# A change to a kernel

A Trainium2 kernel in raw Bass. Each change is traced through the code before it is run; then its result is given, and at the end why.

## The inputs

From the reference program:

~~~python
D_MODEL = 1024
BATCH = 1
SEQ = 1024
DEPTH = 1
EPS = 1e-6
MEM_LEN = 256
SSM_WIDTH = D_MODEL // 2
SSM_GROUP = 16
SSM_GROUPS = SSM_WIDTH // SSM_GROUP
SSM_STATE = 64
SGU_WIDTH = D_MODEL // 2
SGU_HEADS = 4
SGU_HEAD_DIM = SGU_WIDTH // SGU_HEADS
CHUNK = 128
XA_HEADS = 4
XA_HEAD_DIM = 128
XA_WIDTH = XA_HEADS * XA_HEAD_DIM
N_BRANCHES = 3
BRANCH_WIDTH = 512
IN_COLS = SSM_WIDTH + 2 * SGU_WIDTH + XA_WIDTH
N_GROUPS = 8
EXPERTS_PER_GROUP = 8
N_EXPERTS = N_GROUPS * EXPERTS_PER_GROUP
TOP_K = 2
D_FF_EXPERT = D_MODEL // 2
MOE_BLOCK = 128
kernel_name = "hybrid_s5_gmlp_memxattn_hmoe"
~~~

The reference program's inputs, by name, type and shape:

~~~text
x: float32 [1, 1024, 1024]
mem: float32 [1, 256, 1024]
g_mix: float32 [1, 1024]
g_mem: float32 [1, 1024]
w_in: float32 [1, 1024, 2048]
w_gate: float32 [1, 1024, 3072]
b_gate: float32 [1, 3072]
lam_re: float32 [1, 32, 64]
lam_im: float32 [1, 32, 64]
log_dt: float32 [1, 32]
b_re: float32 [1, 32, 64, 16]
b_im: float32 [1, 32, 64, 16]
c_re: float32 [1, 32, 16, 64]
c_im: float32 [1, 32, 16, 64]
d_skip: float32 [1, 512]
w_glu: float32 [1, 512, 1024]
b_glu: float32 [1, 1024]
g_sgu: float32 [1, 512]
w_spatial: float32 [1, 4, 128, 128]
b_spatial: float32 [1, 4, 128]
w_kv: float32 [1, 1024, 1024]
w_branch: float32 [1, 3, 512, 1024]
w_out: float32 [1, 1024, 1024]
g_ffn: float32 [1, 1024]
w_group: float32 [1, 1024, 8]
b_group: float32 [1, 8]
w_router: float32 [1, 1024, 64]
b_router: float32 [1, 64]
w1: float32 [1, 64, 1024, 512]
w3: float32 [1, 64, 1024, 512]
w2: float32 [1, 64, 512, 1024]
g_final: float32 [1024]
~~~

## The kernel

This version passes the check below. Parts that the changes do not touch are left out, as marked.

~~~python
from contextlib import ExitStack
import math
import concourse.bass as bass
from concourse import mybir
F32 = mybir.dt.float32
I32 = mybir.dt.int32
U32 = mybir.dt.uint32
ALU = mybir.AluOpType
ACT = mybir.ActivationFunctionType
AX = mybir.AxisListType
P = 128
D = 1024
KD = D // P
T = 1024
NT = T // P
HALF = 512
MEM = 256
NM = MEM // P
W = 512
KW = W // P
HEADS = 4
G = 32
GH = 16
NP_ = 64
PAIRS = G // 2
STEP = 8
CH = T // STEP
QUADS = 4
QP = PAIRS // QUADS
NG, PER = 8, 8
E = NG * PER
FF = 512
CAP = 64
SLOTS = 3
TURNS = -(-E // SLOTS)
UNITS = E + 2 * T // CAP
SLOT_UNITS = TURNS + 2 * T // CAP
ROUTES = E + NG
EPS = 1e-6
N_SSM, N_BIAS = 18, 6
UP_INC = 16 * 2
ANG, SIN, COS = 14, 30, 32
ROUND = 1.5 * 2 ** 23
TURN_MID = 0.0019350051879882812
TURN_LOW = 2 * math.pi - 6.28125 - TURN_MID
QK_SCALE = 128 ** -0.5
def bc(ap, axis, n):
    x = ap.unsqueeze(axis)
    shape = list(x.shape)
    shape[axis] = n
    return x.broadcast_to(shape)
class Steps:
    def __init__(self, eng, sem):
        self.eng, self.sem, self.base, self.n = eng, sem, 0, 0
    def __call__(self, ins):
        ins.then_inc(self.sem, 1)
        self.n += 1
        self.eng.wait_ge(self.sem, self.base + self.n)
    def enter(self, i, per):
        self.kept = self.base + self.n
        self.base, self.n = self.kept + i * per, 0
    def leave(self, turns, per):
        assert self.n == per, (self.n, per)
        self.base, self.n = self.kept + turns * per, 0
def program(nc, x, mem, g_mix, g_mem, w_in, w_gate, b_gate, lam_re, lam_im, log_dt, b_re, b_im,
# ... lines 66 to 68 left out
    with ctx:
        def sb(name, shape, dt=F32):
            return ctx.enter_context(nc.sbuf_tensor(name, shape, dt))
        def sem(name):
            return ctx.enter_context(nc.semaphore(name))
        act_bank = [ctx.enter_context(nc.psum_tensor(f"act_bank{i}", [P, 512], F32)) for i in range(4)]
        dve_bank = [ctx.enter_context(nc.psum_tensor(f"dve_bank{i}", [P, 512], F32)) for i in range(4)]
# ... lines 76 to 78 left out
        unit = {n: sb(f"unit{n}", [P, 4096]) for n in (4, 7, 10)}
# ... lines 80 to 82 left out
        rows_in = [rows_store[:, D * s:D * (s + 1)] for s in range(2)]
        rows_norm = [rows_store[:, D * s:D * (s + 1)] for s in (2, 3)]
        gain_a = sb("gain_a", [P, D])
        gain_b = sb("gain_b", [P, D])
        lane_row = sb("lane_row", [P, W])
        spatialT = sb("spatialT", [P, HEADS, P])
        ident = sb("ident", [P, P])
# ... lines 90 to 104 left out
        y_row = sb("y_row", [P, 2, NT], I32)
        choice_w = sb("choice_w", [P, 2, NT])
        spans = sb("spans", [1, 3, SLOTS * TURNS], I32)
        unit_tokens = sb("unit_tokens", [CAP, UNITS], I32)
        gather_idx = [sb(f"gather_idx{s}", [CAP, 1], I32) for s in range(SLOTS)]
        nT = norm_store[:, :].rearrange("p (k t) -> p k t", k=KD)
        nT_phase = norm_store[:, :].rearrange("p (k c s) -> p k s c", k=KD, s=STEP)
        h_rows = norm_store[:, :].rearrange("p (i d) -> p i d", i=NT)
        x_rows = mid_store[:, :].rearrange("p (i d) -> p i d", i=NT)
        XC = mid_store[:, 0:4096].rearrange("c (g n) -> c g n", g=G)
        XC_phase = mid_store[:, 0:4096].rearrange("c (g s h) -> c s g h", g=G, s=STEP)
        YC_phase = mid_store[:, 4096:8192].rearrange("c (s w) -> c s w", s=STEP)
        YC = mid_store[:, 4096:8192].rearrange("c (s g j h) -> c g j s h", s=STEP, j=PAIRS, g=2)
        CO = [unit[n][:, 0:PAIRS * 9 * GH].rearrange("p (j t h) -> p j t h", j=PAIRS, t=9) for n in (4, 9)]
# ... lines 119 to 133 left out
        KT = unit[10][0:GH, :].rearrange("h (g t) -> h g t", g=G)
        prep_tmp = unit[10][:, :]
        UT = [unit[10][:, 1024 * s:1024 * (s + 1)].rearrange("p (g c) -> p g c", g=2 * QP) for s in range(2)]
# ... lines 137 to 141 left out
        def tiles(n, k):
            return unit[n][:, :].rearrange("p (k n) -> p k n", k=k)
# ... lines 144 to 162 left out
        xfT = [unit[9][:, 1024 * s:1024 * (s + 1)].rearrange("p (k t) -> p k t", k=KD) for s in range(2)]
# ... lines 164 to 169 left out
        before = unit[10][:, 2560:2560 + (NT + 1) * E].rearrange("p (i e) -> p i e", i=NT + 1)
        lower = unit[10][:, 3136:3264]
        ones = unit[10][:, 3264:3392]
        iota_e = unit[10][:, 3392:3456]
        small = unit[10][:, 3456:3456 + 640]
        exp_out = unit[9][:, 3264:3336]
        cap_steps = small[:, 464:479]
        exp_in = small[:, 546:618]
        spatial_raw = mid_store[:, 0:512].rearrange("t (h s) -> t h s", h=HEADS)
        square_x = [b[:, :] for b in rows_norm]
        square_dump = rows_norm[0][:, 0:HALF]
        cmp_store = unit[9][:, 0:2048]
        w13 = [b[:, :].rearrange("p (w k n) -> p w k n", w=2, k=KD) for b in (pair[5], mid_store, pair[8])]
        w2s = [tiles(n, 4) for n in (7, 4, 10)]
        xg = [rows_in[0], rows_in[1], rows_norm[0]]
        xT = gain_a[:, 0:512].rearrange("p (k t) -> p k t", k=KD)
        silu_g = gain_a[:, 512:768]
        hid = gain_a[:, 768:1024]
        hidT = rows_norm[1][:, 0:256].rearrange("p (j t) -> p j t", j=2)
        y_rows = [rows_norm[1][:, 512:1024], lane_row[:, :], spatialT[:, :, :].rearrange("p h t -> p (h t)")]
        y_pick = [[unit[4 + 2 * s + c][:, 0:D] for c in range(2)] for s in range(2)]
        mix_out = [unit[8 + s][:, 0:D] for s in range(2)]
        square_out = [unit[8 + s][:, D:2 * D] for s in range(2)]
        xf_dram = nc.dram_tensor("xf_rows", [T, D], F32, kind="Internal").ap()
        table_dram = nc.dram_tensor("unit_token_table", [CAP * UNITS, 1], I32, kind="Internal").ap()
        table_rows = table_dram.rearrange("(p n) a -> p (n a)", p=CAP)
        y_dram = nc.dram_tensor("unit_results", [UNITS * CAP, D], F32, kind="Internal").ap()
        act_filled, act_drained = sem("act_filled"), sem("act_drained")
        dve_filled, dve_drained = sem("dve_filled"), sem("dve_drained")
        act_step, dve_step, pool_step = sem("act_step"), sem("dve_step"), sem("pool_step")
        consts_made, masks_made = sem("consts_made"), sem("masks_made")
# ... lines 201 to 205 left out
        gains_loaded, ssm_loaded, bias_loaded = sem("gains_loaded"), sem("ssm_loaded"), sem("bias_loaded")
        gain_loaded = {n: sem(f"gain_{n}_loaded") for n in ("mem", "ffn", "final", "spatial")}
        spatial_loaded, spatial_masked = sem("spatial_loaded"), sem("spatial_masked")
        idx_copied = [sem(f"idx_copied{s}") for s in range(SLOTS)]
        w_loaded = {n: sem(f"w_{n}_loaded") for n in
                    ("ssm", "glu", "k", "vm", "q", "v", "u", "out_lo", "out_hi", "route")}
        gate_loaded = [sem(f"gate_loaded{s}") for s in range(2)]
# ... lines 213 to 221 left out
        merged, xf_made, xf_stored = sem("merged"), sem("xf_made"), [sem(f"xf_stored{s}") for s in range(2)]
        table_cleared, routed, table_filled, tokens_loaded = (
            sem("table_cleared"), sem("routed"), sem("table_filled"), sem("tokens_loaded"))
        group_max, group_sum, hot_made = sem("group_max"), sem("group_sum"), sem("hot_made")
        up_loaded = [sem(f"up_loaded{s}") for s in range(SLOTS)]
        down_loaded = [sem(f"down_loaded{s}") for s in range(SLOTS)]
        per_slot = {n: [sem(f"{n}{s}") for s in range(SLOTS)] for n in
                    ("tok_gathered", "tok_turned", "xT_ready", "gu_ready", "silu_ready", "hid_ready",
                     "hid_turned", "hidT_ready", "y_ready", "y_drained", "y_stored")}
        picked = [sem(f"picked{s}") for s in range(2)]
        pick_used, out_root, out_made = sem("pick_used"), sem("out_root"), sem("out_made")
        out_stored = [sem(f"out_stored{s}") for s in range(2)]
        act_jobs, dve_jobs = {}, {}
        def plan(jobs, name, n):
            jobs[name] = sum(c for _, c in jobs.values()), n
# ... lines 237 to 246 left out
        def job(jobs, name, i=0):
            return jobs[name][0] + i
        def jobs_end(jobs, name):
            return jobs[name][0] + jobs[name][1]
        def out_job(i):
            return job(dve_jobs, "out", 3 * i - 1 if i else 0)
        def logits_job(i):
            return job(dve_jobs, "out", 3 * i + 4 if i < NT - 1 else 3 * i + 2)
        last_of = [max(e for e in range(E) if e % SLOTS == s) for s in range(SLOTS)]
        def each_unit(eng, body, numbered=False):
            def one(e, s, t):
                at = bass.ds(e, 1)
                first = eng.value_load(spans[0:1, 0, at], min_val=0, max_val=SLOT_UNITS)
                end = eng.value_load(spans[0:1, 1, at], min_val=0, max_val=SLOT_UNITS)
                if numbered:
                    shift = eng.value_load(spans[0:1, 2, at], min_val=0, max_val=UNITS)
                with eng.Fori(first, end) as c:
                    if numbered:
                        t = nc.s_assert_within(c + shift, 0, UNITS - 1, skip_runtime_bounds_check_because=(
                            "the units of all experts are at most UNITS"))
                    body(c, s, t)
            with eng.Fori(0, E // SLOTS) as t:
                for s in range(SLOTS):
                    one(t * SLOTS + s, s, t)
            for e in range(E // SLOTS * SLOTS, E):
                one(e, e % SLOTS, e // SLOTS)
# ... lines 273 to 278 left out
            def columns(w, a, n):
                return w[:, a:a + n].rearrange("(k p) n -> p k n", p=P)
# ... lines 281 to 329 left out
            def gate_weights(m, s):
                for i in range(3):
                    sp.dma_start(w_gate_s[s][:, :, i], m(gate_cols)[i]).then_inc(gate_loaded[s], 16)
            def branch_weights(m, s):
                for i in range(3):
                    sp.dma_start(w_br_s[s][:, i], m(branch_cols)[i]).then_inc(gate_loaded[s], 16)
# ... lines 336 to 347 left out
                    def tile_m(a):
                        return a[bass.ds(2 * t + s, 1)].rearrange("m i p k c -> (m i) p k c")
# ... lines 350 to 355 left out
            def expert_up(w_up, s, halves=(0, 1)):
                for z in halves:
                    sp.dma_start(w13[s][:, z].rearrange("p k n -> p (k n)"),
                                 w_up[z].rearrange("e (p k) n -> p (e k n)", p=P)).then_inc(up_loaded[s], 16)
            def expert_down(w_down, s):
                sp.dma_start(w2s[s], w_down.rearrange("e (k p) n -> p (e k) n", p=P)).then_inc(down_loaded[s], 16)
            def expert(at):
                return (w1[0][at], w3[0][at]), w2[0][at]
# ... lines 364 to 387 left out
            def refill(e, s):
                first = sp.value_load(spans[0:1, 0, bass.ds(e, 1)], min_val=0, max_val=SLOT_UNITS)
                up, down = expert(bass.ds(e, 1))
                sp.wait_ge(per_slot["gu_ready"][s], first)
                expert_up(up, s)
                sp.wait_ge(per_slot["y_ready"][s], first)
                expert_down(down, s)
# ... lines 395 to 406 left out
        def _(pool):
# ... lines 408 to 416 left out
            for z in range(2):
                rows = (E + z * (UNITS - E) // 2) * CAP
                for n in range(2):
                    a = rows + n * 4 * P
                    pool.dma_start(y_dram[a:a + 4 * P].rearrange("(p b) d -> p (b d)", p=P), unit[6][:, :]
                                   ).then_inc(results_cleared, 16)
            nc.gpsimd.iota(token_id[:, :], [[P, NT]], base=0, channel_multiplier=1).then_inc(masks_made, 1)
            step(nc.gpsimd.memset(unit_tokens[:, :], 0))
            pool.dma_start(table_rows, unit_tokens[:, :]).then_inc(table_cleared, 16)
            def complex_mul(o, x, y, tmp):
                for dst, a, b, op in ((tmp[0], x[0], y[0], ALU.mult), (tmp[1], x[1], y[1], ALU.mult),
                                      (tmp[2], x[0], y[1], ALU.mult), (tmp[3], x[1], y[0], ALU.mult),
                                      (o[0], tmp[0], tmp[1], ALU.subtract), (o[1], tmp[2], tmp[3], ALU.add)):
                    step(nc.gpsimd.tensor_tensor(dst, a, b, op))
# ... lines 431 to 433 left out
            def double_phases(have):
                for a in range(0, have, 32):
                    n = min(32, have - a)
                    complex_mul([phase[r][:, :, have + a:have + a + n] for r in range(2)],
                                [phase[r][:, :, have - 1:have].broadcast_to([P, PAIRS, n]) for r in range(2)],
                                [phase[r][:, :, a:a + n] for r in range(2)],
                                [b[:, 0:PAIRS * n].rearrange("p (j c) -> p j c", j=PAIRS) for b in phase_tmp])
# ... lines 441 to 471 left out
            with pool.Fori(0, KD // 2) as t:
                for s in range(2):
                    pool.wait_ge(act_drained, t * 12 + (job(act_jobs, "gates", 6 * s + 6) - 12))
                    nc.gpsimd.tensor_copy(gate_bias_now[:, s], gate_bias[:, :, bass.ds(2 * t + s, 1)].rearrange(
                        "p i m -> p (i m)")).then_inc(gate_bias_picked, 1)
            pool.wait_ge(dve_filled, jobs_end(dve_jobs, "branches"))
            step(nc.gpsimd.memset(ones, 1.0))
            nc.gpsimd.affine_select(out=lower, in_=ones, compare_op=ALU.is_gt, fill=0.0, base=0,
                                    pattern=[[1, P]], channel_multiplier=-1).then_inc(masks_made, 1)
            nc.gpsimd.iota(iota_e, [[1, E]], base=0, channel_multiplier=0,
                           allow_small_or_imprecise_dtypes=True).then_inc(masks_made, 1)
            nc.gpsimd.iota(cap_steps, [[CAP, 15]], base=CAP, channel_multiplier=0,
                           allow_small_or_imprecise_dtypes=True).then_inc(masks_made, 1)
            pool.wait_ge(routed, 1)
            pool.wait_ge(table_cleared, 16)
            pool.wait_ge(masks_made, 1)
            for c in range(2):
                for i in range(NT):
                    pool.indirect_dma_start(
                        table_dram, bass.IndirectOffsetOnAxis(ap=table_row[:, c, i:i + 1], axis=0),
                        token_id[:, i:i + 1], None).then_inc(table_filled, 16)
            pool.wait_ge(table_filled, 16 * 2 * NT)
            pool.dma_start(unit_tokens[:, :], table_rows).then_inc(tokens_loaded, 16)
            for s in range(2):
                pool.wait_ge(xf_stored[s], 16 * NT // 2)
            pool.wait_ge(act_filled, jobs_end(act_jobs, "xfT"))
            def gather(c, s, u):
                pool.wait_ge(per_slot["tok_turned"][s], c + 1)
                pool.wait_ge(tokens_loaded, 16)
                nc.gpsimd.tensor_copy(gather_idx[s][:, :], unit_tokens[:, bass.ds(u, 1)]
                                      ).then_inc(idx_copied[s], 1)
                pool.wait_ge(idx_copied[s], c + 1)
                pool.nop(nofuse=True)
                pool.indirect_dma_start(xg[s][0:CAP, :], None, xf_dram,
                                        bass.IndirectOffsetOnAxis(ap=gather_idx[s][:, 0:1], axis=0)
                                        ).then_inc(per_slot["tok_gathered"][s], 16)
            each_unit(pool, gather, numbered=True)
            ends = [pool.value_load(spans[0:1, 1, e:e + 1], min_val=0, max_val=SLOT_UNITS) for e in last_of]
            for s in range(SLOTS):
                pool.wait_ge(per_slot["y_stored"][s], ends[s] * 32 + 32)
            pool.nop(nofuse=True)
            for i in range(NT):
                s = i % 2
# ... lines 515 to 521 left out
        def _(pe):
            def act_bank_for(n):
                if n >= 4:
                    pe.wait_ge(act_drained, n - 3)
                return act_bank[n % 4]
            def dve_bank_for(n):
                if n >= 4:
                    pe.wait_ge(dve_drained, n - 3)
                return dve_bank[n % 4]
            def accumulate(out_, pairs, first=True):
                for n, (stationary, moving) in enumerate(pairs):
                    ins = nc.tensor.matmul(out_, stationary, moving, start=first and n == 0,
                                           stop=n == len(pairs) - 1)
                return ins
            def turn(bank, blocks, rows=P):
                for n, block_ in enumerate(blocks):
                    ins = nc.tensor.transpose(bank[:, n * rows:(n + 1) * rows], block_, ident[0:rows, 0:rows])
                return ins
# ... lines 540 to 645 left out
            def scores(i):
                for n in range(2):
                    bank = act_bank_for(job(act_jobs, "scores", 2 * i + n))
                    for h in range(2):
                        ins = nc.tensor.matmul(bank[:, h * MEM:(h + 1) * MEM], qT[:, 2 * n + h, i * P:(i + 1) * P],
                                               kT[:, 2 * n + h], start=True, stop=True)
                    ins.then_inc(act_filled, 1)
# ... lines 653 to 711 left out
            def project(i):
                for z in range(2):
                    bank = dve_bank_for(out_job(i) + z)
                    ins = accumulate(bank[:, :], [(mergedT[:, k, i * P:(i + 1) * P],
                                                   w_out_s[k // 4][:, k % 4, z * HALF:(z + 1) * HALF]) for k in range(KD)])
                    ins.then_inc(dve_filled, 1)
            project(0)
            for i in range(NT):
# ... lines 720 to 722 left out
                for n in range(2):
                    bank = act_bank_for(job(act_jobs, "xfT", 2 * i + n))
                    ins = turn(bank, [rows_norm[i % 2][:, k * P:(k + 1) * P] for k in range(4 * n, 4 * n + 4)])
                    ins.then_inc(act_filled, 1)
                pe.wait_ge(act_drained, job(act_jobs, "xfT", 2 * i + 2))
                bank = dve_bank_for(logits_job(i))
                ins = accumulate(bank[:, 0:ROUTES], [(xfT[i % 2][:, k], w_route[:, k]) for k in range(KD)])
                ins.then_inc(dve_filled, 1)
            pe.wait_ge(hot_made, 1)
            pe.wait_ge(masks_made, 4)
            for n, stationary in enumerate((lower, ones)):
                bank = dve_bank_for(job(dve_jobs, "rank", n))
                nc.tensor.matmul(bank[:, :], stationary, both.rearrange("p i e -> p (i e)"), start=True, stop=True
                                 ).then_inc(dve_filled, 1)
            pe.wait_ge(dve_drained, jobs_end(dve_jobs, "rank"))
            pe.wait_ge(routed, 1)
            for s in range(SLOTS):
                pe.sem_inc(per_slot["tok_turned"][s], 1)
            def work(c, s, t):
                pe.wait_ge(per_slot["tok_gathered"][s], (c + 1) * 16)
                pe.nop(nofuse=True)
                turn_to = dve_bank[0]
                for k in range(KD):
                    ins = nc.tensor.transpose(turn_to[:, k * CAP:(k + 1) * CAP], xg[s][0:CAP, k * P:(k + 1) * P],
                                              ident[0:CAP, 0:CAP])
                ins.then_inc(per_slot["tok_turned"][s], 1)
                pe.wait_ge(per_slot["xT_ready"][s], c + 1)
                pe.wait_ge(up_loaded[s], (t + 1) * UP_INC)
                for k in range(KD):
                    for h in range(2):
                        ins = nc.tensor.matmul(
                            act_bank[0][h * CAP:(h + 1) * CAP, :].rearrange("t (w n) -> t w n", w=2), xT[:, k],
                            w13[s][:, :, k, h * FF // 2:(h + 1) * FF // 2], start=k == 0, stop=k == KD - 1)
                ins.then_inc(per_slot["gu_ready"][s], 1)
                pe.wait_ge(per_slot["hid_ready"][s], c + 1)
                turn(dve_bank[1], [hid[:, j * P:(j + 1) * P] for j in range(2)]
                     ).then_inc(per_slot["hid_turned"][s], 1)
                pe.wait_ge(per_slot["hidT_ready"][s], c + 1)
                pe.wait_ge(down_loaded[s], (t + 1) * 16)
                pe.wait_ge(per_slot["y_drained"][s], c + 1)
                for n in range(4):
                    h, j = n // 2, n % 2
                    for z in range(2):
                        ins = nc.tensor.matmul(act_bank[1 + s][z * CAP:(z + 1) * CAP, :],
                                               hidT[:, j, h * CAP:(h + 1) * CAP],
                                               w2s[s][:, n, z * HALF:(z + 1) * HALF], start=n == 0, stop=n == 3)
                ins.then_inc(per_slot["y_ready"][s], 1)
            each_unit(pe, work)
        @block.scalar
        def _(act):
            step = Steps(act, act_step)
            act.dma_start(gain_a[:, :], bc(g_mix[0], 0, P)).then_inc(gains_loaded, 16)
            act.wait_ge(consts_made, 3)
            def drained(ins):
                ins.then_inc(act_drained, 1)
            def mean_root(src, dump, s, width=D):
                step(nc.scalar.activation(dump, src, ACT.Square, scale=width ** -0.5,
                                          accum_out=meansq[:, s:s + 1]))
                nc.scalar.activation(root[:, s:s + 1], meansq[:, s:s + 1], ACT.Sqrt, bias=consts[:, 0:1]
                                     ).then_inc(root_made[s], 1)
            def drain(name, i, dst, func=ACT.Copy, width=512, shape=None, bias=None):
                n = job(act_jobs, name, i)
                act.wait_ge(act_filled, n + 1)
                src = act_bank[n % 4][:, 0:width]
                if shape:
                    src = src.rearrange(shape[0], **shape[1])
                kw = {"bias": bias} if bias is not None else {}
                ins = nc.scalar.activation(dst, src, func, **kw)
                drained(ins)
                return ins
# ... lines 793 to 892 left out
            act.wait_ge(routed, 1)
            for s in range(SLOTS):
                act.sem_inc(per_slot["y_drained"][s], 1)
                act.sem_inc(per_slot["y_stored"][s], 32)
            def unit_work(c, s, u):
                act.wait_ge(per_slot["gu_ready"][s], c + 1)
                nc.scalar.activation(silu_g, act_bank[0][:, 0:256], ACT.Silu).then_inc(per_slot["silu_ready"][s], 1)
                act.wait_ge(per_slot["y_ready"][s], c + 1)
                act.wait_ge(per_slot["y_stored"][s], c * 32 + 32)
                nc.scalar.activation(y_rows[s], act_bank[1 + s][:, :], ACT.Copy).then_inc(per_slot["y_drained"][s], 1)
                act.wait_ge(per_slot["y_drained"][s], c + 2)
                for z in range(2):
                    act.dma_start(y_dram[bass.ds(u * CAP, CAP), z * HALF:(z + 1) * HALF],
                                  y_rows[s][z * CAP:(z + 1) * CAP]).then_inc(per_slot["y_stored"][s], 16)
            each_unit(act, unit_work, numbered=True)
            for i in range(NT):
                s = i % 2
                act.wait_ge(pick_used, i + 1)
# ... lines 911 to 917 left out
        def _(dve):
            v = nc.vector
            step = Steps(dve, dve_step)
            def inverse_root(a, b):
                at = slice(a, b)
                step(v.tensor_scalar(var[:, at], meansq[:, at], EPS, None, ALU.add))
                step(v.reciprocal(rstd[:, at], root[:, at]))
                step(v.tensor_tensor(var[:, at], var[:, at], rstd[:, at], ALU.mult))
                step(v.tensor_tensor(var[:, at], var[:, at], rstd[:, at], ALU.mult))
                step(v.tensor_scalar(var[:, at], var[:, at], -0.5, 1.5, ALU.mult, ALU.add))
                step(v.tensor_tensor(rstd[:, at], rstd[:, at], var[:, at], ALU.mult))
            def norm(dst, src, s, gain):
                return v.scalar_tensor_tensor(out=dst, in0=src, scalar=rstd[:, s:s + 1], in1=gain,
                                              op0=ALU.mult, op1=ALU.mult)
            dve.wait_ge(gains_loaded, 16)
            def drain(name, i, emit):
                n = job(dve_jobs, name, i)
                dve.wait_ge(dve_filled, n + 1)
                return emit(dve_bank[n % 4]).then_inc(dve_drained, 1)
# ... lines 937 to 944 left out
            def L(n, m=1):
                return lam_v[:, n] if m == 1 else lam_v[:, n:n + m]
            def tt(o, a, b, op):
                step(v.tensor_tensor(o, a, b, op))
            def ts(o, a, s1, op0, s2=None, op1=None):
                step(v.tensor_scalar(o, a, s1, s2, op0, op1) if op1 is not None else v.tensor_scalar(o, a, s1, None, op0))
            def mac(o, a, s, b, op0=ALU.mult, op1=ALU.add):
                step(v.scalar_tensor_tensor(out=o, in0=a, scalar=s, in1=b, op0=op0, op1=op1))
# ... lines 953 to 1005 left out
            def complex_mul(o, a, b, tmp, conj_a=False):
                tt(tmp[0], a[0], b[0], ALU.mult)
                tt(tmp[1], a[1], b[1], ALU.mult)
                tt(tmp[2], a[0], b[1], ALU.mult)
                tt(tmp[3], a[1], b[0], ALU.mult)
                tt(o[0], tmp[0], tmp[1], ALU.add if conj_a else ALU.subtract)
                tt(o[1], tmp[2], tmp[3], ALU.subtract if conj_a else ALU.add)
            def lane_tmp(n, shape):
                size = math.prod(shape[1:])
                names = "abcd"[:len(shape) - 1]
                flat = prep_tmp[:, n * 1024:n * 1024 + size]
                return flat.rearrange(f"p ({' '.join(names)}) -> p {' '.join(names)}",
                                      **{k: s for k, s in zip(names, shape[1:])})
# ... lines 1019 to 1121 left out
            def maxima(i):
                b = i % 2
                for n in range(2):
                    k = job(act_jobs, "scores", 2 * i + n)
                    dve.wait_ge(act_filled, k + 1)
                    step(v.tensor_reduce(soft[:, b, 2, 2 * n:2 * n + 2],
                                         act_bank[k % 4][:, :].rearrange("p (h m) -> p h m", h=2), AX.X, ALU.max))
                v.tensor_scalar(soft[:, b, 0], soft[:, b, 2], -QK_SCALE, None, ALU.mult).then_inc(max_made, 1)
                dve.wait_ge(max_made, i + 1)
# ... lines 1131 to 1179 left out
            def residual(i):
                s = i % 2
                dve.wait_ge(x_loaded[s], 16 * (2 + i // 2))
                for z in range(2):
                    n = out_job(i) + z
                    dve.wait_ge(dve_filled, n + 1)
                    cols = slice(z * HALF, (z + 1) * HALF)
                    v.tensor_tensor(h_rows[:, i, cols], dve_bank[n % 4][:, :], rows_in[s][:, cols], ALU.add
                                    ).then_inc(dve_drained, 1)
            residual(0)
            for i in range(NT):
# ... lines 1191 to 1193 left out
                norm(rows_norm[s].rearrange("p (k q) -> p k q", k=KD), h_rows[:, i].rearrange("p (q k) -> p k q", k=KD),
                     s, gain_a[:, :].rearrange("p (q k) -> p k q", k=KD)).then_inc(xf_made, 1)
                if i + 1 < NT:
                    residual(i + 1)
                n = logits_job(i)
                dve.wait_ge(dve_filled, n + 1)
                v.tensor_tensor(logits[:, i], dve_bank[n % 4][:, 0:ROUTES], route_bias[:, :], ALU.add
                                ).then_inc(dve_drained, 1)
            dve.wait_ge(dve_drained, logits_job(NT - 1) + 1)
            dve.wait_ge(masks_made, 4)
            def S(n, m=1):
                a = small[:, NT * n:NT * (n + m)]
                return a
            def first_index(dst, values, top, iota, tmp):
                n = values.shape[2]
                tt(tmp, values, bc(top, 2, n), ALU.is_lt)
                step(v.scalar_tensor_tensor(out=tmp, in0=tmp, scalar=1000.0, in1=bc(iota, 1, NT),
                                            op0=ALU.mult, op1=ALU.add))
                step(v.tensor_reduce(dst, tmp, AX.X, ALU.min))
# ... lines 1213 to 1241 left out
            dve.wait_ge(dve_drained, b + 1)
            n_units, ends, first_unit, all_ends = (small[:, 200 + 66 * n:266 + 66 * n] for n in range(4))
            step(v.memset(n_units, 0.0))
            over = cmp_store[:, 0:E * 15].rearrange("p (e k) -> p e k", k=15)
            tt(over, bc(before[:, NT], 2, 15), bc(cap_steps, 1, E), ALU.is_gt)
            step(v.tensor_reduce(n_units[:, 0:E], over, AX.X, ALU.add))
            ts(n_units[:, 0:E], n_units[:, 0:E], 1.0, ALU.add)
            for s in range(SLOTS):
                step(v.tensor_tensor_scan(ends[:, s:66:SLOTS], ones[:, 0:TURNS], n_units[:, s:66:SLOTS], 0.0,
                                          ALU.mult, ALU.add))
# ... lines 1252 to 1264 left out
                step(v.tensor_reduce(pos[:, c], pick, AX.X, ALU.add))
                tt(pick, hot[c], bc(unit_base[:, 0:E], 1, NT), ALU.mult)
                step(v.tensor_reduce(base[:, c], pick, AX.X, ALU.add))
            over = cmp_store[:, 0:2 * NT * 15].rearrange("p (n k) -> p n k", k=15)
            tt(over, bc(small[:, 128:144], 2, 15), bc(cap_steps, 1, 2 * NT), ALU.is_ge)
            step(v.tensor_reduce(small[:, 160:176], over, AX.X, ALU.add))
            mac(res, blk, float(-CAP), pos)
            mac(res, res, float(UNITS), base)
            tt(res, res, blk, ALU.add)
            step(v.tensor_copy(table_row[:, :, :], res))
            mac(res, base, float(CAP), pos)
# ... lines 1276 to 1280 left out
            step(v.reciprocal(choice_w[:, 0], den))
            tt(choice_w[:, 1], choice_w[:, 0], ratio, ALU.mult)
            v.tensor_copy(route_mark[:, :], choice_w[:, 0, 0:1]).then_inc(routed, 1)
            def unit_work(c, s, t):
                dve.wait_ge(per_slot["tok_turned"][s], c + 2)
                v.tensor_copy(xT, dve_bank[0][:, :].rearrange("p (k t) -> p k t", k=KD)
                              ).then_inc(per_slot["xT_ready"][s], 1)
                dve.wait_ge(per_slot["silu_ready"][s], c + 1)
                v.tensor_tensor(hid, silu_g, act_bank[0][:, 256:512], ALU.mult).then_inc(per_slot["hid_ready"][s], 1)
                dve.wait_ge(per_slot["hid_turned"][s], c + 1)
                v.tensor_copy(hidT, dve_bank[1][:, 0:256].rearrange("p (j t) -> p j t", j=2)
                              ).then_inc(per_slot["hidT_ready"][s], 1)
            each_unit(dve, unit_work)
            dve.wait_ge(gain_loaded["final"], 16)
            for i in range(NT):
                s = i % 2
# ... lines 1297 to 1305 left out
_INS = ["x", "mem", "g_mix", "g_mem", "w_in", "w_gate", "b_gate", "lam_re", "lam_im", "log_dt", "b_re", "b_im",
        "c_re", "c_im", "d_skip", "w_glu", "b_glu", "g_sgu", "w_spatial", "b_spatial", "w_kv", "w_branch",
        "w_out", "g_ffn", "w_group", "b_group", "w_router", "b_router", "w1", "w3", "w2", "g_final"]
def kernel(**inputs):
# ... lines 1310 to 1314 left out
    for name in _INS:
        a = np.ascontiguousarray(inputs[name])
        arrays[f"in_{name}"] = a
        args.append(nc.dram_tensor(f"in_{name}", a.shape, mybir.dt.from_np(a.dtype), kind="ExternalInput").ap())
    args.append(nc.dram_tensor("out_0", (1, T, D), F32, kind="ExternalOutput").ap())
# ... lines 1320 to 1322 left out
~~~

## The check

Each version is built for the chip and then run in the instruction-level simulator with its race detector on. The run must end, and the outputs must be finite and agree with the reference within bounds. A version can fail by a data race, a semaphore race, a deadlock, NaN or inf, wrong values, a read of memory that it has not written, or a refusal by the build. The simulator fills memory that was never written with NaN and refuses most reads of bytes that still belong to an earlier tile. The race detector takes semaphore waits and drains, with what follows from them, as order. Queue order serves between TensorE's matmuls and transposes, except in the row-tile case below; on another engine it does not order a compute instruction's write after an earlier compute instruction's read, whatever the distance. It also counts as data races, when nothing orders them, two engines on one PSUM bank and 32-partition quadrant, reads included; two matmuls from different row tiles of one tiling mode into one bank and quadrant; and two Pool instructions in which different Q7 cores both read or both write the same 16 partitions, the cores being counted from each operand's start partition. A wait on an engine's compute instruction covers its earlier compute instructions. Most reads of SBUF or PSUM bytes last written under another tensor's name are refused, padding included.

## Change 1, to the kernel above

~~~diff
--- before.py
+++ after.py
@@ -30,7 +30,8 @@
 NG, PER = 8, 8
 E = NG * PER
 FF = 512
-CAP = 64
+CAP = 32
+QUARTERS = P // CAP
 SLOTS = 3
 TURNS = -(-E // SLOTS)
 UNITS = E + 2 * T // CAP
@@ -106,7 +107,7 @@
         choice_w = sb("choice_w", [P, 2, NT])
         spans = sb("spans", [1, 3, SLOTS * TURNS], I32)
         unit_tokens = sb("unit_tokens", [CAP, UNITS], I32)
-        gather_idx = [sb(f"gather_idx{s}", [CAP, 1], I32) for s in range(SLOTS)]
+        gather_idx = sb("gather_idx", [CAP, 1], I32)
         nT = norm_store[:, :].rearrange("p (k t) -> p k t", k=KD)
         nT_phase = norm_store[:, :].rearrange("p (k c s) -> p k s c", k=KD, s=STEP)
         h_rows = norm_store[:, :].rearrange("p (i d) -> p i d", i=NT)
@@ -173,20 +174,19 @@
         iota_e = unit[10][:, 3392:3456]
         small = unit[10][:, 3456:3456 + 640]
         exp_out = unit[9][:, 3264:3336]
-        cap_steps = small[:, 464:479]
         exp_in = small[:, 546:618]
         spatial_raw = mid_store[:, 0:512].rearrange("t (h s) -> t h s", h=HEADS)
         square_x = [b[:, :] for b in rows_norm]
         square_dump = rows_norm[0][:, 0:HALF]
-        cmp_store = unit[9][:, 0:2048]
         w13 = [b[:, :].rearrange("p (w k n) -> p w k n", w=2, k=KD) for b in (pair[5], mid_store, pair[8])]
         w2s = [tiles(n, 4) for n in (7, 4, 10)]
-        xg = [rows_in[0], rows_in[1], rows_norm[0]]
-        xT = gain_a[:, 0:512].rearrange("p (k t) -> p k t", k=KD)
-        silu_g = gain_a[:, 512:768]
-        hid = gain_a[:, 768:1024]
-        hidT = rows_norm[1][:, 0:256].rearrange("p (j t) -> p j t", j=2)
-        y_rows = [rows_norm[1][:, 512:1024], lane_row[:, :], spatialT[:, :, :].rearrange("p h t -> p (h t)")]
+        FQ, DQ = FF // QUARTERS, D // QUARTERS
+        xg = rows_in[0][0:CAP, :]
+        xT = gain_a[:, 0:256].rearrange("p (k t) -> p k t", k=KD)
+        silu_g = gain_a[:, 256:384]
+        hid = gain_a[:, 384:512]
+        hidT = gain_a[:, 512:640].rearrange("p (j t) -> p j t", j=QUARTERS)
+        y_rows = [rows_norm[1][:, 0:DQ], lane_row[:, 0:DQ], spatialT[:, 0:2, :].rearrange("p h t -> p (h t)")]
         y_pick = [[unit[4 + 2 * s + c][:, 0:D] for c in range(2)] for s in range(2)]
         mix_out = [unit[8 + s][:, 0:D] for s in range(2)]
         square_out = [unit[8 + s][:, D:2 * D] for s in range(2)]
@@ -206,7 +206,8 @@
         gains_loaded, ssm_loaded, bias_loaded = sem("gains_loaded"), sem("ssm_loaded"), sem("bias_loaded")
         gain_loaded = {n: sem(f"gain_{n}_loaded") for n in ("mem", "ffn", "final", "spatial")}
         spatial_loaded, spatial_masked = sem("spatial_loaded"), sem("spatial_masked")
-        idx_copied = [sem(f"idx_copied{s}") for s in range(SLOTS)]
+        idx_copied = sem("idx_copied")
+        tok_gathered, tok_turned, xT_ready = sem("tok_gathered"), sem("tok_turned"), sem("xT_ready")
         w_loaded = {n: sem(f"w_{n}_loaded") for n in
                     ("ssm", "glu", "k", "vm", "q", "v", "u", "out_lo", "out_hi", "route")}
         gate_loaded = [sem(f"gate_loaded{s}") for s in range(2)]
@@ -223,10 +224,11 @@
         table_cleared, routed, table_filled, tokens_loaded = (
             sem("table_cleared"), sem("routed"), sem("table_filled"), sem("tokens_loaded"))
         group_max, group_sum, hot_made = sem("group_max"), sem("group_sum"), sem("hot_made")
+        tokens_cleared = sem("tokens_cleared")
         up_loaded = [sem(f"up_loaded{s}") for s in range(SLOTS)]
         down_loaded = [sem(f"down_loaded{s}") for s in range(SLOTS)]
         per_slot = {n: [sem(f"{n}{s}") for s in range(SLOTS)] for n in
-                    ("tok_gathered", "tok_turned", "xT_ready", "gu_ready", "silu_ready", "hid_ready",
+                    ("gu_ready", "silu_ready", "hid_ready",
                      "hid_turned", "hidT_ready", "y_ready", "y_drained", "y_stored")}
         picked = [sem(f"picked{s}") for s in range(2)]
         pick_used, out_root, out_made = sem("pick_used"), sem("out_root"), sem("out_made")
@@ -253,18 +255,15 @@
         def logits_job(i):
             return job(dve_jobs, "out", 3 * i + 4 if i < NT - 1 else 3 * i + 2)
         last_of = [max(e for e in range(E) if e % SLOTS == s) for s in range(SLOTS)]
-        def each_unit(eng, body, numbered=False):
+        def each_unit(eng, body):
             def one(e, s, t):
                 at = bass.ds(e, 1)
                 first = eng.value_load(spans[0:1, 0, at], min_val=0, max_val=SLOT_UNITS)
                 end = eng.value_load(spans[0:1, 1, at], min_val=0, max_val=SLOT_UNITS)
-                if numbered:
-                    shift = eng.value_load(spans[0:1, 2, at], min_val=0, max_val=UNITS)
+                shift = eng.value_load(spans[0:1, 2, at], min_val=0, max_val=UNITS)
                 with eng.Fori(first, end) as c:
-                    if numbered:
-                        t = nc.s_assert_within(c + shift, 0, UNITS - 1, skip_runtime_bounds_check_because=(
-                            "the units of all experts are at most UNITS"))
-                    body(c, s, t)
+                    body(c, s, nc.s_assert_within(c + shift, 0, UNITS - 1, skip_runtime_bounds_check_because=(
+                        "the units of all experts are at most UNITS")), t)
             with eng.Fori(0, E // SLOTS) as t:
                 for s in range(SLOTS):
                     one(t * SLOTS + s, s, t)
@@ -421,7 +420,7 @@
                     pool.dma_start(y_dram[a:a + 4 * P].rearrange("(p b) d -> p (b d)", p=P), unit[6][:, :]
                                    ).then_inc(results_cleared, 16)
             nc.gpsimd.iota(token_id[:, :], [[P, NT]], base=0, channel_multiplier=1).then_inc(masks_made, 1)
-            step(nc.gpsimd.memset(unit_tokens[:, :], 0))
+            step(nc.gpsimd.memset(unit_tokens[:, :], T))
             pool.dma_start(table_rows, unit_tokens[:, :]).then_inc(table_cleared, 16)
             def complex_mul(o, x, y, tmp):
                 for dst, a, b, op in ((tmp[0], x[0], y[0], ALU.mult), (tmp[1], x[1], y[1], ALU.mult),
@@ -480,8 +479,10 @@
                                     pattern=[[1, P]], channel_multiplier=-1).then_inc(masks_made, 1)
             nc.gpsimd.iota(iota_e, [[1, E]], base=0, channel_multiplier=0,
                            allow_small_or_imprecise_dtypes=True).then_inc(masks_made, 1)
-            nc.gpsimd.iota(cap_steps, [[CAP, 15]], base=CAP, channel_multiplier=0,
-                           allow_small_or_imprecise_dtypes=True).then_inc(masks_made, 1)
+            for s in range(2):
+                pool.wait_ge(xf_stored[s], 16 * NT // 2)
+            pool.wait_ge(act_filled, jobs_end(act_jobs, "xfT"))
+            nc.gpsimd.memset(xg, 0.0).then_inc(tokens_cleared, 1)
             pool.wait_ge(routed, 1)
             pool.wait_ge(table_cleared, 16)
             pool.wait_ge(masks_made, 1)
@@ -492,23 +493,21 @@
                         token_id[:, i:i + 1], None).then_inc(table_filled, 16)
             pool.wait_ge(table_filled, 16 * 2 * NT)
             pool.dma_start(unit_tokens[:, :], table_rows).then_inc(tokens_loaded, 16)
-            for s in range(2):
-                pool.wait_ge(xf_stored[s], 16 * NT // 2)
-            pool.wait_ge(act_filled, jobs_end(act_jobs, "xfT"))
-            def gather(c, s, u):
-                pool.wait_ge(per_slot["tok_turned"][s], c + 1)
-                pool.wait_ge(tokens_loaded, 16)
-                nc.gpsimd.tensor_copy(gather_idx[s][:, :], unit_tokens[:, bass.ds(u, 1)]
-                                      ).then_inc(idx_copied[s], 1)
-                pool.wait_ge(idx_copied[s], c + 1)
+            pool.wait_ge(tokens_cleared, 1)
+            pool.wait_ge(tokens_loaded, 16)
+            def gather(c, s, u, t):
+                nc.gpsimd.tensor_copy(gather_idx[:, :], unit_tokens[:, bass.ds(u, 1)]).then_inc(idx_copied, 1)
+                pool.wait_ge(idx_copied, u + 1)
+                pool.wait_ge(tok_turned, u + 1)
                 pool.nop(nofuse=True)
-                pool.indirect_dma_start(xg[s][0:CAP, :], None, xf_dram,
-                                        bass.IndirectOffsetOnAxis(ap=gather_idx[s][:, 0:1], axis=0)
-                                        ).then_inc(per_slot["tok_gathered"][s], 16)
-            each_unit(pool, gather, numbered=True)
+                pool.indirect_dma_start(xg, None, xf_dram,
+                                        bass.IndirectOffsetOnAxis(ap=gather_idx[:, 0:1], axis=0),
+                                        bounds_check=T - 1, oob_is_err=False).then_inc(tok_gathered, 16)
+            each_unit(pool, gather)
+            pool.sem_inc(tok_gathered, 16)
             ends = [pool.value_load(spans[0:1, 1, e:e + 1], min_val=0, max_val=SLOT_UNITS) for e in last_of]
             for s in range(SLOTS):
-                pool.wait_ge(per_slot["y_stored"][s], ends[s] * 32 + 32)
+                pool.wait_ge(per_slot["y_stored"][s], ends[s] * (16 * QUARTERS) + 16 * QUARTERS)
             pool.nop(nofuse=True)
             for i in range(NT):
                 s = i % 2
@@ -729,44 +728,39 @@
                 ins = accumulate(bank[:, 0:ROUTES], [(xfT[i % 2][:, k], w_route[:, k]) for k in range(KD)])
                 ins.then_inc(dve_filled, 1)
             pe.wait_ge(hot_made, 1)
-            pe.wait_ge(masks_made, 4)
+            pe.wait_ge(masks_made, 3)
             for n, stationary in enumerate((lower, ones)):
                 bank = dve_bank_for(job(dve_jobs, "rank", n))
                 nc.tensor.matmul(bank[:, :], stationary, both.rearrange("p i e -> p (i e)"), start=True, stop=True
                                  ).then_inc(dve_filled, 1)
             pe.wait_ge(dve_drained, jobs_end(dve_jobs, "rank"))
             pe.wait_ge(routed, 1)
-            for s in range(SLOTS):
-                pe.sem_inc(per_slot["tok_turned"][s], 1)
-            def work(c, s, t):
-                pe.wait_ge(per_slot["tok_gathered"][s], (c + 1) * 16)
+            pe.sem_inc(tok_turned, 1)
+            def turn_tokens(u):
+                pe.wait_ge(tok_gathered, (u + 1) * 16)
                 pe.nop(nofuse=True)
-                turn_to = dve_bank[0]
-                for k in range(KD):
-                    ins = nc.tensor.transpose(turn_to[:, k * CAP:(k + 1) * CAP], xg[s][0:CAP, k * P:(k + 1) * P],
-                                              ident[0:CAP, 0:CAP])
-                ins.then_inc(per_slot["tok_turned"][s], 1)
-                pe.wait_ge(per_slot["xT_ready"][s], c + 1)
+                turn(dve_bank[0], [xg[:, k * P:(k + 1) * P] for k in range(KD)], CAP).then_inc(tok_turned, 1)
+            def work(c, s, u, t):
+                pe.wait_ge(xT_ready, u + 1)
                 pe.wait_ge(up_loaded[s], (t + 1) * UP_INC)
                 for k in range(KD):
-                    for h in range(2):
+                    for h in range(QUARTERS):
                         ins = nc.tensor.matmul(
-                            act_bank[0][h * CAP:(h + 1) * CAP, :].rearrange("t (w n) -> t w n", w=2), xT[:, k],
-                            w13[s][:, :, k, h * FF // 2:(h + 1) * FF // 2], start=k == 0, stop=k == KD - 1)
+                            act_bank[0][h * CAP:(h + 1) * CAP, 0:2 * FQ].rearrange("t (w n) -> t w n", w=2), xT[:, k],
+                            w13[s][:, :, k, h * FQ:(h + 1) * FQ], start=k == 0, stop=k == KD - 1)
                 ins.then_inc(per_slot["gu_ready"][s], 1)
+                turn_tokens(u + 1)
                 pe.wait_ge(per_slot["hid_ready"][s], c + 1)
-                turn(dve_bank[1], [hid[:, j * P:(j + 1) * P] for j in range(2)]
-                     ).then_inc(per_slot["hid_turned"][s], 1)
+                turn(dve_bank[1], [hid]).then_inc(per_slot["hid_turned"][s], 1)
                 pe.wait_ge(per_slot["hidT_ready"][s], c + 1)
                 pe.wait_ge(down_loaded[s], (t + 1) * 16)
                 pe.wait_ge(per_slot["y_drained"][s], c + 1)
-                for n in range(4):
-                    h, j = n // 2, n % 2
-                    for z in range(2):
-                        ins = nc.tensor.matmul(act_bank[1 + s][z * CAP:(z + 1) * CAP, :],
-                                               hidT[:, j, h * CAP:(h + 1) * CAP],
-                                               w2s[s][:, n, z * HALF:(z + 1) * HALF], start=n == 0, stop=n == 3)
+                for j in range(QUARTERS):
+                    for z in range(QUARTERS):
+                        ins = nc.tensor.matmul(act_bank[1 + s][z * CAP:(z + 1) * CAP, 0:DQ], hidT[:, j],
+                                               w2s[s][:, j, z * DQ:(z + 1) * DQ], start=j == 0, stop=j == QUARTERS - 1)
                 ins.then_inc(per_slot["y_ready"][s], 1)
+            turn_tokens(0)
             each_unit(pe, work)
         @block.scalar
         def _(act):
@@ -893,18 +887,18 @@
             act.wait_ge(routed, 1)
             for s in range(SLOTS):
                 act.sem_inc(per_slot["y_drained"][s], 1)
-                act.sem_inc(per_slot["y_stored"][s], 32)
-            def unit_work(c, s, u):
+                act.sem_inc(per_slot["y_stored"][s], 16 * QUARTERS)
+            def unit_work(c, s, u, t):
                 act.wait_ge(per_slot["gu_ready"][s], c + 1)
-                nc.scalar.activation(silu_g, act_bank[0][:, 0:256], ACT.Silu).then_inc(per_slot["silu_ready"][s], 1)
+                nc.scalar.activation(silu_g, act_bank[0][:, 0:FQ], ACT.Silu).then_inc(per_slot["silu_ready"][s], 1)
                 act.wait_ge(per_slot["y_ready"][s], c + 1)
-                act.wait_ge(per_slot["y_stored"][s], c * 32 + 32)
-                nc.scalar.activation(y_rows[s], act_bank[1 + s][:, :], ACT.Copy).then_inc(per_slot["y_drained"][s], 1)
+                act.wait_ge(per_slot["y_stored"][s], c * (16 * QUARTERS) + 16 * QUARTERS)
+                nc.scalar.activation(y_rows[s], act_bank[1 + s][:, 0:DQ], ACT.Copy).then_inc(per_slot["y_drained"][s], 1)
                 act.wait_ge(per_slot["y_drained"][s], c + 2)
-                for z in range(2):
-                    act.dma_start(y_dram[bass.ds(u * CAP, CAP), z * HALF:(z + 1) * HALF],
+                for z in range(QUARTERS):
+                    act.dma_start(y_dram[bass.ds(u * CAP, CAP), z * DQ:(z + 1) * DQ],
                                   y_rows[s][z * CAP:(z + 1) * CAP]).then_inc(per_slot["y_stored"][s], 16)
-            each_unit(act, unit_work, numbered=True)
+            each_unit(act, unit_work)
             for i in range(NT):
                 s = i % 2
                 act.wait_ge(pick_used, i + 1)
@@ -1200,7 +1194,7 @@
                 v.tensor_tensor(logits[:, i], dve_bank[n % 4][:, 0:ROUTES], route_bias[:, :], ALU.add
                                 ).then_inc(dve_drained, 1)
             dve.wait_ge(dve_drained, logits_job(NT - 1) + 1)
-            dve.wait_ge(masks_made, 4)
+            dve.wait_ge(masks_made, 3)
             def S(n, m=1):
                 a = small[:, NT * n:NT * (n + m)]
                 return a
@@ -1242,10 +1236,9 @@
             dve.wait_ge(dve_drained, b + 1)
             n_units, ends, first_unit, all_ends = (small[:, 200 + 66 * n:266 + 66 * n] for n in range(4))
             step(v.memset(n_units, 0.0))
-            over = cmp_store[:, 0:E * 15].rearrange("p (e k) -> p e k", k=15)
-            tt(over, bc(before[:, NT], 2, 15), bc(cap_steps, 1, E), ALU.is_gt)
-            step(v.tensor_reduce(n_units[:, 0:E], over, AX.X, ALU.add))
-            ts(n_units[:, 0:E], n_units[:, 0:E], 1.0, ALU.add)
+            ts(n_units[:, 0:E], before[:, NT], CAP / 2 - 0.5, ALU.add, 1.0 / CAP, ALU.mult)
+            ts(n_units[:, 0:E], n_units[:, 0:E], ROUND, ALU.add)
+            ts(n_units[:, 0:E], n_units[:, 0:E], ROUND, ALU.subtract, 1.0, ALU.max)
             for s in range(SLOTS):
                 step(v.tensor_tensor_scan(ends[:, s:66:SLOTS], ones[:, 0:TURNS], n_units[:, s:66:SLOTS], 0.0,
                                           ALU.mult, ALU.add))
@@ -1265,9 +1258,9 @@
                 step(v.tensor_reduce(pos[:, c], pick, AX.X, ALU.add))
                 tt(pick, hot[c], bc(unit_base[:, 0:E], 1, NT), ALU.mult)
                 step(v.tensor_reduce(base[:, c], pick, AX.X, ALU.add))
-            over = cmp_store[:, 0:2 * NT * 15].rearrange("p (n k) -> p n k", k=15)
-            tt(over, bc(small[:, 128:144], 2, 15), bc(cap_steps, 1, 2 * NT), ALU.is_ge)
-            step(v.tensor_reduce(small[:, 160:176], over, AX.X, ALU.add))
+            ts(blk, pos, CAP / 2 - 0.5, ALU.subtract, 1.0 / CAP, ALU.mult)
+            ts(blk, blk, ROUND, ALU.add)
+            ts(blk, blk, ROUND, ALU.subtract)
             mac(res, blk, float(-CAP), pos)
             mac(res, res, float(UNITS), base)
             tt(res, res, blk, ALU.add)
@@ -1281,15 +1274,18 @@
             step(v.reciprocal(choice_w[:, 0], den))
             tt(choice_w[:, 1], choice_w[:, 0], ratio, ALU.mult)
             v.tensor_copy(route_mark[:, :], choice_w[:, 0, 0:1]).then_inc(routed, 1)
-            def unit_work(c, s, t):
-                dve.wait_ge(per_slot["tok_turned"][s], c + 2)
-                v.tensor_copy(xT, dve_bank[0][:, :].rearrange("p (k t) -> p k t", k=KD)
-                              ).then_inc(per_slot["xT_ready"][s], 1)
+            def take_tokens(u):
+                dve.wait_ge(tok_turned, u + 2)
+                v.tensor_copy(xT, dve_bank[0][:, 0:KD * CAP].rearrange("p (k t) -> p k t", k=KD)
+                              ).then_inc(xT_ready, 1)
+            def unit_work(c, s, u, t):
                 dve.wait_ge(per_slot["silu_ready"][s], c + 1)
-                v.tensor_tensor(hid, silu_g, act_bank[0][:, 256:512], ALU.mult).then_inc(per_slot["hid_ready"][s], 1)
+                v.tensor_tensor(hid, silu_g, act_bank[0][:, FQ:2 * FQ], ALU.mult).then_inc(per_slot["hid_ready"][s], 1)
                 dve.wait_ge(per_slot["hid_turned"][s], c + 1)
-                v.tensor_copy(hidT, dve_bank[1][:, 0:256].rearrange("p (j t) -> p j t", j=2)
+                v.tensor_copy(hidT, dve_bank[1][:, 0:P].rearrange("p (j t) -> p j t", j=QUARTERS)
                               ).then_inc(per_slot["hidT_ready"][s], 1)
+                take_tokens(u + 1)
+            take_tokens(0)
             each_unit(dve, unit_work)
             dve.wait_ge(gain_loaded["final"], 16)
             for i in range(NT):
~~~

### Trace

1. Hunks in order.
 - `CAP` 64→32, so `QUARTERS`=4, `UNITS`=128, `SLOT_UNITS`=86.
 - `gather_idx` goes from three tensors to one.
 - `cap_steps` and `cmp_store` go; `xg`, `xT`, `silu_g`, `hid`, `hidT`, `y_rows` are re-laid, with one `xg` in `rows_in[0]`.
 - `idx_copied`, `tok_gathered`, `tok_turned`, `xT_ready` become single semaphores; `tokens_cleared` is new.
 - `each_unit` always passes `u` and `t`.
 - Pool: `unit_tokens` filled with `T`; the `cap_steps` iota goes; `memset(xg)` added; the gather is reordered and bounds-checked; a final `sem_inc(tok_gathered, 16)`.
 - PE: `masks_made` wait 3; `turn_tokens` one unit ahead; four column quarters.
 - ACT: four stores per unit, 64 counts.
 - DVE: rounding replaces the compares; `take_tokens` one unit ahead.

2. Sizes. `UNITS*CAP` = 4096 rows. Clears start at (64+0)·32 = 2048 and (64+32)·32 = 3072, two blocks of 512 rows each, so 2048..4095 is covered. Every expert has at least one unit, so units 0..63 are stored. `table_rows` is [32,128], matching `unit_tokens`. SBUF use grows only slightly, by the wider `unit_tokens`.

3. Does the rounding equal the old counts? n=0: 15.5/32=0.484→0, then max gives 1. n=32: 47.5/32=1.484→1. n=33: 48.5/32=1.516→2. For `blk`: pos 31 gives 0.484→0, pos 32 gives 0.516→1. No ties arise, and each `ROUND` add is its own fp32 instruction. The values hold. The definition of `blk` is left out.

4. `masks_made`: `token_id`, `lower` and `iota_e` give 3; PE and DVE wait for 3. The removed iota took the fourth count with it. Consistent.

5. `memset(xg, 0.0)` now runs before `routed`. Can DVE still be reading `rows_in[0]` in `residual`? The `xf_stored` waits cover all eight stores; the store of row block 7 follows `norm` 7, which follows `residual(7)` on DVE. The store code is left out, but the printed full counts imply this chain. Gathers follow `wait_ge(tokens_cleared, 1)`. Rows skipped by index 1024 > `T - 1` therefore hold zeros or an older token, which is finite and never picked.

6. PE shapes. Transposes: 32-partition blocks, `ident[0:32,0:32]`, outputs of 32 columns, 8·32=256 in `dve_bank[0]`, one row tile. Up: K=128, M=32, output partitions 32h, moving [128,2,128], 256 columns. `start` at k=0 applies in each quadrant; the Trainium skill's PSUM page makes the zero region bank × quadrants written, so the quarters do not clear each other. `hid` [128,128] transposes once; `hidT[:, j]` is feature quarter j, matching `w2s[s][:, j]`. Down: 256 columns in each of four quadrants. All 128 partitions are written before ACT and DVE read them.

7. Banks and buffers in the look-ahead. `turn_tokens(u+1)` overwrites `dve_bank[0]` after PE waited `xT_ready ≥ u+1`, so the copy of u is done. `take_tokens(u+1)` overwrites `xT` after `hid_turned`, which follows the up matmuls. `silu_g` for u+1 needs `gu_ready`, which needs `xT_ready ≥ u+2`, which follows DVE's read of `silu_g`. `act_bank[0]` closes by the same chain. `hidT` closes because its next write waits for a transpose behind the down matmuls. While ACT reads `act_bank[0]`, PE is in `dve_bank[0]`, another bank.

8. `xg` reuse: gather u waits `tok_turned ≥ u+1`. PE gives 1 at the start and one per turn, so the value u+1 means unit u−1 was transposed. Closed for the data buffer.

9. `gather_idx` reuse: what orders the copy of u against the gather of u−1? Order on Pool:
 `tensor_copy(gather_idx[:, :], unit_tokens[:, bass.ds(u, 1)])`, `wait_ge(idx_copied, u + 1)`, `wait_ge(tok_turned, u + 1)`, nop, `indirect_dma_start(... ap=gather_idx[:, 0:1] ...)`.
 - u=0: copy, `idx_copied`=1, `tok_turned`≥1, gather 0 issued, reading `gather_idx`.
 - u=1: the next Pool data instruction is the copy that writes `gather_idx`. The `tok_turned ≥ 2` wait, which would prove gather 0 complete, comes after it. The last wait before the copy was `tok_turned ≥ 1`, met by the initial `sem_inc`.
 - Middle, u=40: before copy 40 Pool has seen `tok_turned ≥ 40`, meaning unit 38 was turned. Gather 39 has just been issued and nothing has waited for it.
 In the old order `wait_ge(per_slot["tok_turned"][s], c + 1)` preceded the copy, and each slot had its own buffer.

10. Could queue order close step 9? The check says that outside TensorE it does not order a compute instruction's write after an earlier compute instruction's read. The nop precedes the gather and does not separate it from the next copy. The `Fori` edge and the value loads wait on no semaphore of the gather. The Trainium skill's DMA page leaves completion to the semaphore, here `tok_gathered`, on which Pool does not wait. The finding stands: a write after read on `gather_idx`, from unit 1 on. If the offset read were counted as finished at issue, this would vanish; the skill does not say that it is.

11. `pool.sem_inc(tok_gathered, 16)` after the loop. With N units, gather N−1 has only been issued when this increment fires. The count was 16(N−1), so the increment alone can bring it to 16N, which is what `turn_tokens(N-1)` waits for. The wait can be met by an increment other than the gather's, and the transpose of `xg` then races with the DMA. This is a second fault, at the last unit, where mixed increments also make a semaphore race.

12. Counts elsewhere. `y_stored`: 64 to begin, 64 per unit; ACT waits c·64+64, and the end wait is `ends`·64+64. DVE's `take_tokens(N)` pairs with PE's `turn_tokens(N)`, released by the final increment, so no hang follows. `u` must run in loop order; the lines building `spans` are left out, though a constant `shift` per expert fits that. `y_rows[0]` in `rows_norm[1]` is first written behind the Pool waits on `xf_stored` and on the transposes.

13. Weighing. Shapes, values and bank use hold. Two order faults remain: the reuse of `gather_idx`, met at unit 1 on every schedule, and the early `tok_gathered` increment, met only at the last unit. The forecast is a data race on `gather_idx`; the semaphore race is the next likeliest outcome.

Verdict before the run: it fails with a data race (chance of passing: 12 in 100).

### Result

The version failed with a data race.

~~~text
RaceCondition: Single-core race (core 0)
WRITE(gather_idx) without proper synchronization with prior op READ(gather_idx) that updates tok_gathered to 16, but this WRITE only waited on tok_gathered >= 0.
Prior Instruction I-756 :  PL DMACopy out=[dt.float32@rows_store_set:[[4096, 32], [1, 1024]]] in=[dt.float32@xf_rows_set:[[1024, 1024], [1, 1024]], dt.int32@gather_idx_set:[[1, 32], [1, 1]], R[Pool_val_1023_754]] queue=qPoolDynamic mode=Copy oob_is_err=False cce_op=AluOpType.bypass single_packet=False ant_dge_precooked=False  update:S[tok_gathered]+=16
Current Instruction I-809 :  PL TensorCopy out=[dt.int32@gather_idx_set:[[1, 32], [1, 1]]] in=[dt.int32@unit_tokens_set:R[Pool_tmp_814][[128, 32], [1, 1]]]  update:S[idx_copied]++1
~~~

## Trying a fix

Step 9 found this fault. Gather I-756 is the READ(gather_idx) that raises tok_gathered to 16, and copy I-809, the next unit's WRITE(gather_idx), has waited only for tok_gathered >= 0. The same slip stands at `pool.sem_inc(tok_gathered, 16)` (step 11), mended here too.

~~~diff
--- before.py
+++ after.py
@@ -497,7 +497,7 @@
             pool.wait_ge(tokens_loaded, 16)
             def gather(c, s, u, t):
+                pool.wait_ge(tok_turned, u + 1)
                 nc.gpsimd.tensor_copy(gather_idx[:, :], unit_tokens[:, bass.ds(u, 1)]).then_inc(idx_copied, 1)
                 pool.wait_ge(idx_copied, u + 1)
-                pool.wait_ge(tok_turned, u + 1)
                 pool.nop(nofuse=True)
                 pool.indirect_dma_start(xg, None, xf_dram,
@@ -505,4 +505,7 @@
                                         bounds_check=T - 1, oob_is_err=False).then_inc(tok_gathered, 16)
             each_unit(pool, gather)
+            last_end = pool.value_load(spans[0:1, 1, E - 1:E], min_val=0, max_val=SLOT_UNITS)
+            last_shift = pool.value_load(spans[0:1, 2, E - 1:E], min_val=0, max_val=UNITS)
+            pool.wait_ge(tok_turned, last_end + last_shift + 1)
             pool.sem_inc(tok_gathered, 16)
             ends = [pool.value_load(spans[0:1, 1, e:e + 1], min_val=0, max_val=SLOT_UNITS) for e in last_of]
~~~

`tok_turned` at u + 1 proves unit u - 1 transposed, hence its gather landed, before the copy rewrites `gather_idx`. After the loop, `last_end + last_shift` is the unit count N, so the added wait puts the extra increment behind the last gather and PE's wait for it. PE reaches N + 1 without that increment, so no deadlock should arise. The risks are the summed register count and a hidden fault in left-out lines; both look small. Chance of passing: 80 in 100.

The patched version stopped with an error in the simulator.

~~~text
RuntimeError: Attempt to update semaphore #136 tok_gathered but it's being used by a software dma
~~~

### A second try, on top of the first

The message no longer names `gather_idx`. It refuses an update of tok_gathered, the semaphore raised by the gathers that Pool issues as software DMAs. The only other update printed is `pool.sem_inc(tok_gathered, 16)`, a line of the change. The first try ordered that line behind the last gather but left its kind alone, so its patch fell short: waiting cannot make an engine's increment acceptable there. The `y_stored` increments are no parallel, because ACT issues those stores. PE's `turn_tokens(u + 1)` for the last unit still waits for 16 · (N + 1), with N the unit count, so the sixteen counts must come from a DMA. One more gather through the last `gather_idx`, behind `tok_turned` at N + 1, supplies them and leaves the look-ahead of PE and DVE as it is. A nop precedes it, as in `gather`.

~~~diff
--- before.py
+++ after.py
@@ -508,5 +508,8 @@
             last_shift = pool.value_load(spans[0:1, 2, E - 1:E], min_val=0, max_val=UNITS)
             pool.wait_ge(tok_turned, last_end + last_shift + 1)
-            pool.sem_inc(tok_gathered, 16)
+            pool.nop(nofuse=True)
+            pool.indirect_dma_start(xg, None, xf_dram,
+                                    bass.IndirectOffsetOnAxis(ap=gather_idx[:, 0:1], axis=0),
+                                    bounds_check=T - 1, oob_is_err=False).then_inc(tok_gathered, 16)
             ends = [pool.value_load(spans[0:1, 1, e:e + 1], min_val=0, max_val=SLOT_UNITS) for e in last_of]
             for s in range(SLOTS):
~~~

All counts of `tok_gathered` now come from Pool's gathers. The extra one rewrites `xg` only after unit N - 1 was transposed, and `gather_idx` is not written again. PE's extra turn precedes the last unit's `y_ready`, hence its stores and Pool's wait for `y_stored`, so later reuse of the buffer is ordered. The remaining risks are a fault this stop hid, in the order or the values, and a wrong unit sum if `spans` is built otherwise. Chance of passing: 83 in 100.

The patched version passed the check.

The run confirms the moved wait together with the closing gather; the closing gather was not run without the moved wait, nor was the patched version run on a chip. The fault is cured, but copy u no longer overlaps gather u − 1, and one extra gather moves rows nobody uses. "Must come from a DMA" is too strong: PE and DVE could instead skip the turn past the last unit, a way that was not tried. The unit sum guesses at the left-out `spans` lines.

## Why change 1 failed

The rule comes from the check and the message: queue order outside TensorE does not order a compute instruction's write after the offset read of an earlier indirect DMA. Before the change, `pool.wait_ge(per_slot["tok_turned"][s], c + 1)` preceded the copy, into a buffer of its own slot.

The loose increment comes under two rules. An increment that a `wait_ge` did not count is safe when ordered after that wait or after the increments it counted; the added wait gives this order. The simulator also refuses an engine's update of a semaphore that a software DMA uses. Before the change, only gathers raised the `tok_gathered` semaphores.

Whether a chip would be harmed by the reuse of `gather_idx` is unclear: the Trainium skill's DMA page says that Q7 cores generate SWDGE descriptors, but the argument here does not establish when an indirect DMA has finished reading its offsets relative to the next Pool instruction.

The trace in hindsight. The forecast was right. Step 9 decided it, naming the two instructions and unit 1. The result settles step 10's doubt for the checker: the offset read counts until an ordering that rests on the DMA's completion semaphore. On a chip it stays open. Step 11's race was never reported; its count recomputes, and the line was at fault in a second way that the trace did not foresee: the first try, which kept it behind a wait, was stopped because a software DMA uses that semaphore. The patched version lets a last gather supply the 16, behind `tok_turned` at N + 1. Steps 3 (`blk`), 5 (the store of `xf`) and 12 (`spans`) rested partly on left-out lines.

To carry over. When per-slot index buffers of an indirect DMA are merged into one, check that a wait proving the previous gather complete stands before the next write of the indices, not only before the next gather.
